# A change to a kernel

A Trainium2 kernel in Tile. Each change is traced through the code before it is run; then its result is given, and at the end why.

## The inputs

From the reference program:

~~~python
D_MODEL = 1024
BATCH = 1
SEQ = 2048
DEPTH = 1
CTX_LEN = 256
GRID_W = 64
RET_HEADS = 4
RET_DK = 128
RET_DV = 128
RET_CHUNK = 128
RET_W = RET_HEADS * RET_DV
RET_SCALE = RET_DK ** -0.5
ATT_HEADS = 8
ATT_KV_HEADS = 2
ATT_GROUP = ATT_HEADS // ATT_KV_HEADS
ATT_HD = 64
ATT_W = ATT_HEADS * ATT_HD
ATT_SCALE = ATT_HD ** -0.5
Q_BLOCK = 128
MIX_W = RET_W + ATT_W
D_FF = 4 * D_MODEL
ROPE_BASE = 10000.0
EPS = 1e-6
RQ_OFF = 0
RK_OFF = RQ_OFF + RET_HEADS * RET_DK
RV_OFF = RK_OFF + RET_HEADS * RET_DK
RG_OFF = RV_OFF + RET_W
AQ_OFF = RG_OFF + RET_W
AK_OFF = AQ_OFF + ATT_W
AV_OFF = AK_OFF + ATT_KV_HEADS * ATT_HD
D_IN = AV_OFF + ATT_KV_HEADS * ATT_HD
SPLIT_IDX = [RK_OFF, RV_OFF, RG_OFF, AQ_OFF, AK_OFF, AV_OFF]
kernel_name = "hybrid_retention_gqa_dit_layer"
_drawn_inputs = setup_inputs
def setup_inputs(seed: int = 0) -> dict:
    key = jax.random.key(seed)
    ks = jax.random.split(key, 17)
    f32 = jnp.float32
    nrm = lambda k, shape, s: jax.random.normal(k, shape, f32) * s
    base_rate = -(5.0 + jnp.arange(RET_HEADS, dtype=f32)) * np.float32(np.log(2.0))
    return {
        "x": nrm(ks[0], (BATCH, SEQ, D_MODEL), 1.0),
        "c": nrm(ks[1], (BATCH, D_MODEL), 1.0),
        "ctx": nrm(ks[2], (BATCH, CTX_LEN, D_MODEL), 1.0),
        "c_ctx": nrm(ks[3], (D_MODEL,), 1.0),
        "w_mod": nrm(ks[4], (DEPTH, D_MODEL, 6 * D_MODEL), 0.01),
        "b_mod": nrm(ks[5], (DEPTH, 6 * D_MODEL), 0.02),
        "norm1_g": 1.0 + nrm(ks[6], (DEPTH, D_MODEL), 0.02),
        "norm2_g": 1.0 + nrm(ks[7], (DEPTH, D_MODEL), 0.02),
        "w_in": nrm(ks[8], (DEPTH, D_MODEL, D_IN), D_MODEL ** -0.5),
        "w_out": nrm(ks[9], (DEPTH, MIX_W, D_MODEL), MIX_W ** -0.5),
        "ret_log_rate": base_rate[None, None, :] + nrm(ks[10], (DEPTH, 2, RET_HEADS), 0.05),
        "ret_gn_g": 1.0 + nrm(ks[11], (DEPTH, RET_W), 0.02),
        "q_norm_g": 1.0 + nrm(ks[12], (DEPTH, ATT_HD), 0.02),
        "k_norm_g": 1.0 + nrm(ks[13], (DEPTH, ATT_HD), 0.02),
        "w_ff1": nrm(ks[14], (DEPTH, D_MODEL, D_FF), D_MODEL ** -0.5),
        "w_ff2": nrm(ks[15], (DEPTH, D_FF, D_MODEL), D_FF ** -0.5),
        "final_norm_g": 1.0 + nrm(ks[16], (D_MODEL,), 0.02),
    }
def setup_inputs(seed=0):
    import zlib
    import numpy as np
    out = dict(_drawn_inputs(seed))
    spreads = {}
    factors = {'ctx': 4.538,
     'c_ctx': 7.475,
     'norm1_g': 8.0,
     'norm2_g': 8.0,
     'ret_gn_g': 8.0,
     'q_norm_g': 8.0,
     'k_norm_g': 8.0,
     'final_norm_g': 2.86}
    for name, (base, spread) in spreads.items():
        noise = np.random.default_rng([zlib.crc32(name.encode()), seed]).standard_normal(out[name].shape)
        drawn = base * np.exp(spread * noise) if base else spread * noise
        out[name] = jnp.asarray(drawn.astype(out[name].dtype))
    for name, factor in factors.items():
        out[name] = (out[name] * factor).astype(out[name].dtype)
    return out
~~~

## The kernel

This version passes the check below. Parts that the changes do not touch are left out, as marked.

~~~python
import math
from contextlib import ExitStack
import numpy as np
import concourse.bass as bass
import concourse.tile as tile
from concourse import mybir
from concourse._compat import with_exitstack
from concourse.masks import make_identity
F32 = mybir.dt.float32
F32R = mybir.dt.float32r
F16 = mybir.dt.float16
BF16 = mybir.dt.bfloat16
# ... lines 13 to 15 left out
AX = mybir.AxisListType
PSUM = bass.MemoryType.PSUM
DRAM = bass.MemoryType.DRAM
P = 128
D = 1024
KT = D // P
SEQ = 2048
CTX = 256
NT = SEQ // P
# ... lines 25 to 28 left out
HD = 64
DFF = 4096
EPS = 1e-6
# ... lines 32 to 36 left out
C_RQ, C_RK, C_RV, C_RG, C_AQ, C_AKV = 0, 512, 1024, 1536, 2048, 2560
# ... lines 38 to 42 left out
def layer_kernel(ctx: ExitStack, tc: tile.TileContext, a: dict, out: bass.AP):
    nc = tc.nc
    mm = nc.tensor.matmul
    const = ctx.enter_context(tc.tile_pool(name="const", bufs=1, reuse_waits="tile"))
# ... lines 47 to 49 left out
    def split(hi, lo, src, eng=None):
        nc.scalar.activation(hi, src, AF.Copy)
        (eng or nc.vector).tensor_tensor(lo, src, f32(hi), op=ALU.subtract)
    def split16(hi, lo, src, eng=None):
        nc.scalar.activation(hi, src, AF.Copy)
        (eng or nc.vector).tensor_tensor(lo, src, hi, op=ALU.subtract)
    half = const.tile([P, 8], F32, name="half")
    nc.gpsimd.memset(half, -0.5)
    def rsqrt(pool, src, n, scale, tag):
        v, y = (pool.tile([P, 8], F32, name=f"r{x}_{tag}", tag=f"r{x}")[:, :n] for x in "vy")
        nc.gpsimd.tensor_scalar(v, src, scale, EPS, op0=ALU.mult, op1=ALU.add)
        nc.gpsimd.tensor_tensor(y, v, half[:, :n], op=ALU.pow)
        return y
    def scratch(name, n, shape, dtype=F32):
        return [dram.tile(shape, dtype, name=f"{name}{i}", tag=f"{name}{i}") for i in range(n)]
    rk_d = scratch("rk", NK, [P, 512])
    rv_d = scratch("rv", NK, [P, 512])
    rg_d = scratch("rg", NT, [P, 512])
    aq_d = scratch("aq", NT, [P, 2, 4, P], F16)
    qt_d = scratch("qt", NT, [P, 512])
    kt_d = scratch("kt", NT, [P, 512])
    av_d = dram.tile([P, 2, NK, HD], F32, name="av", tag="av")
    sf_d = scratch("sf", NT, [P, 512])
    vm_d = dram.tile([P], F32, name="vm", tag="vm")
    sm_d = dram.tile([P, 6], F32, name="smd", tag="smd")
# ... lines 75 to 81 stand in the diff
    s1 = const.tile([P, 2, KT], F32, name="s1")
    a2 = const.tile([P, KT], F32, name="a2")
    s2 = const.tile([P, KT], F32, name="s2")
# ... lines 85 to 91 stand in the diff
        nc.vector.tensor_scalar_max(x, x, 1e-15)
        nc.vector.tensor_single_scalar(x.bitcast(I32), x.bitcast(I32), 0x7F800000, op=ALU.bitwise_and)
    keep = ctx.enter_context(ExitStack())
    kp = keep.enter_context(tc.tile_pool(name="kp", bufs=1, reuse_waits="tile"))
    ks = kp.tile([P, 2, NK * P], F16, name="ks")
    wv = kp.tile([P, 2, NK, VW + 1], F16, name="wv")
# ... lines 98 to 101 left out
    class Group:
        def __init__(self, n, t, g):
            self.n, self.t, self.g = n, t, g
            self.p, self.hi, self.lo, self.s, self.m = {}, {}, {}, {}, {}
        def load(self, pool=None, tag="qr", bufs=4):
            self.qr = (pool or qp).tile([P, 2, 4, P], F16, name="qr", tag=tag, bufs=bufs)
# ... lines 108 to 124 left out
        def maximum(self, i):
            h, r = i // 9, i % 9
            m = self.m.pop(i)
            if r < 8:
                src, dst = m, self.nm[:, h, r // 4, r % 4 : r % 4 + 1]
            else:
                src, dst = m.rearrange("p (e k) -> p e k", e=2), self.nm[:, h, :, 4]
# ... lines 132 to 137 left out
        def turn(self):
# ... lines 139 to 143 left out
        def rows2(self):
            lo = self.qr[96:, 1]
# ... lines 146 to 156 left out
        def cast(self, j):
            hi = self.hi[j] = pp.tile([P, 2, 512], F16, name="phi", tag="phi")
            nc.scalar.activation(hi, self.p[j], AF.Copy)
        def low(self, j, i=None):
            if i in (None, 0):
                self.lo[j] = pp.tile([P, 2, 512], F16, name="plo", tag="plo")
            lo, p, hi = self.lo[j], self.p[j], self.hi[j]
# ... lines 164 to 167 left out
        def values(self, j):
# ... lines 169 to 172 left out
            hi, lo = self.hi.pop(j), self.lo.pop(j)
# ... lines 174 to 188 left out
        def combine(self, ats):
            if self.g == 0:
                ats[self.t] = room_tile("ma")
            at = ats[self.t][:, 4 * HD * self.g : 4 * HD * (self.g + 1)]
# ... lines 193 to 197 left out
    with ExitStack() as st:
        xp = st.enter_context(tc.tile_pool(name="xp", bufs=4, reuse_waits="tile"))
        tp = st.enter_context(tc.tile_pool(name="tp", bufs=2, reuse_waits="tile"))
        hp = st.enter_context(tc.tile_pool(name="hp", bufs=6, reuse_waits="tile"))
        wp = st.enter_context(tc.tile_pool(name="wp", bufs=6, reuse_waits="tile"))
        sg = st.enter_context(tc.tile_pool(name="sg", bufs=3, reuse_waits="tile"))
        op = st.enter_context(tc.tile_pool(name="op", bufs=2, reuse_waits="tile"))
        sm = st.enter_context(tc.tile_pool(name="sm", bufs=3, reuse_waits="tile"))
        one = st.enter_context(tc.tile_pool(name="one", bufs=1, reuse_waits="tile"))
        psM = st.enter_context(tc.tile_pool(name="psM", bufs=1, space=PSUM, reuse_waits="tile"))
        psT = st.enter_context(tc.tile_pool(name="psT", bufs=2, space=PSUM, reuse_waits="tile"))
        psO = st.enter_context(tc.tile_pool(name="psO", bufs=5, space=PSUM, reuse_waits="tile"))
# ... lines 210 to 226 left out
            def __init__(self, q, b):
                self.q, self.w = q, {}
                self.b = b[:, q % 2 * self.W : (q % 2 + 1) * self.W]
# ... lines 230 to 267 left out
            def add(i, k):
                w = x.pop((i, k))
                if k == 0:
                    x["acc"] = one.tile([P, 512], F32, name="macc", tag="mb")
                for r in range(2):
                    c, acc = cc[:, k + r, :1], x["acc"]
                    if k + r == 0:
                        nc.vector.tensor_scalar_mul(acc, w[:, r], c)
                    else:
                        nc.vector.scalar_tensor_tensor(acc, w[:, r], c, acc, op0=ALU.mult, op1=ALU.add)
                if (i, k) != (1, KT - 2):
                    load(*((i, k + 2) if k + 2 < KT else (1, 0)))
# ... lines 280 to 282 left out
                    x["ps"] = psM.tile([P, 512], F32, name="mps", tag="mps")
# ... lines 284 to 314 left out
            ss = sm.tile([P, k], F32, name="ss", tag=f"ss{k}", bufs=2)
# ... lines 316 to 319 left out
                junk = tp.tile([P, D], BF16, name="junk", tag="junk", bufs=1)
# ... lines 321 to 356 left out
            hi = wp.tile([P, 2, 512], F32R, name="whi", tag="whi")
            lo = wp.tile([P, 2, 512], F32R, name="wlo", tag="wlo")
# ... lines 359 to 362 left out
        g2 = one.tile([P, 2, 2, HD], F32, name="g2")
# ... lines 364 to 380 left out
            t1 = op.tile([P, 512], F32, name="t1", tag="t1")
            t2 = op.tile([P, 512], F32, name="t2", tag="t2")
# ... lines 383 to 409 left out
        later = []
        def post(col, kind, i, ps):
# ... lines 412 to 419 left out
                y = op.tile([P, 512], F32, name="ys", tag="ys")
# ... lines 421 to 446 left out
                y = op.tile([P, 512], F32, name="ys", tag="ys")
# ... lines 448 to 457 left out
                y = op.tile([P, 512], F32, name="ys", tag="ys")
# ... lines 459 to 472 left out
            else:
# ... lines 474 to 489 left out
                def turn(kn=kn):
# ... lines 491 to 495 left out
        def value_parts():
# ... lines 497 to 513 left out
            def scale():
# ... lines 515 to 539 left out
        def ff_scales():
            x = {}
            def spread():
                w = xp.tile([P, D], F32, name="fs", tag="x", bufs=6)
# ... lines 544 to 558 left out
            def scales():
                b = x["b"] = sm.tile([P, 16], F32, name="fsb", tag="fsb", bufs=1)
                nc.vector.tensor_reduce(
                    b[:, 10:16], x["m"].rearrange("p (q a) -> p a q", a=6), axis=AX.X, op=ALU.max
                )
                nc.vector.tensor_copy(b[:, :4], b[:, 10:14])
                w1, w2, ma, ms, h, c = (b[:, i : i + 1] for i in range(6))
                nc.vector.scalar_tensor_tensor(h, ma, 32.0, ms, op0=ALU.mult, op1=ALU.add)
                nc.vector.tensor_scalar_mul(h, h, 1.001)
                nc.vector.tensor_tensor(c, ma, ms, op=ALU.add)
                nc.vector.scalar_tensor_tensor(c, w1, 1025.0, c, op0=ALU.mult, op1=ALU.mult)
                for v in (w1, w2, h, c):
                    binade(v)
                nc.vector.reciprocal(b[:, 6:7], h)
                nc.vector.tensor_scalar_mul(b[:, 6:7], b[:, 6:7], 4096.0)
                for v in (a2, s2):
                    nc.vector.tensor_scalar_mul(v, v, b[:, 6:7])
                nc.vector.reciprocal(sc1, w1)
                nc.vector.tensor_scalar_mul(sc1, sc1, 4096.0)
                nc.vector.reciprocal(b[:, 7:8], c)
# ... lines 579 to 593 stand in the diff
                nc.vector.tensor_reduce(m, g, axis=AX.X, op=ALU.max, apply_absolute_value=True)
                for v in (w, y, m):
                    binade(v)
                nc.vector.tensor_scalar_mul(y, y, 2.0**-10)
                nc.vector.tensor_tensor(gns[:, 0:1], y, y, op=ALU.mult)
# ... lines 599 to 602 left out
                nc.vector.reciprocal(t, sco)
                for i, v in enumerate((y, inv)):
                    h = xp.tile([P, D], F32, name="fh", tag="x", bufs=6)
                    nc.vector.tensor_scalar(h, g, t, v, op0=ALU.mult, op1=ALU.mult)
                    nc.sync.dma_start(g1_d[i].unsqueeze(0), h[:1])
            return [spread, scales, output_scales]
        def decay_tables():
            x = {}
            def load():
                x["rel"] = xp.tile([P, 4, P], F32, name="rel", tag="x", bufs=6)
                nc.sync.dma_start(x["rel"], a["rel"])
                w = x["w"] = xp.tile([P, D], F32, name="dw", tag="x", bufs=6)
                nc.sync.dma_start(w[:, :8], a["ret_log_rate"][0].rearrange("a b -> (a b)").partition_broadcast(P))
                nc.sync.dma_start(w[:, 8:10], a["pos"])
            def rates():
                w = x["w"]
                lr, u, w1, ln, z, zz, lg, big = (w[:, 8 * i : 8 * i + 8] for i in (0, 2, 3, 4, 5, 6, 7, 8))
# ... lines 620 to 648 left out
            def rest():
# ... lines 650 to 667 left out
        def products(ps, h, w, width, ks):
            hi, lo = h
            for k in ks:
                wh, wl = (x[:, k % 2, :width] for x in w[k // 2])
# ... lines 672 to 674 left out
        def start():
# ... lines 676 to 678 left out
            pairs = [load_x(G[i : i + 2]) for i in range(0, len(G), 2)]
            hs, w, begun, raw = new_h(G), [], {}, []
# ... lines 681 to 720 left out
        hs, w, begun = start()
# ... lines 722 to 779 left out
        for fn in later:
            fn()
    attn = ctx.enter_context(ExitStack())
    side = ctx.enter_context(ExitStack())
    def pool(stack, name, bufs=1, **kw):
        return stack.enter_context(tc.tile_pool(name=name, bufs=bufs, reuse_waits="tile", **kw))
# ... lines 786 to 791 left out
    sm = pool(side, "sm2", 3, side="right")
    xp = pool(side, "wx", 2, side="right")
    banks = ctx.enter_context(ExitStack())
# ... lines 795 to 810 left out
    def bank(i, shape=(P, 4, P)):
        return psX.tile(list(shape), F32, name=f"bank{i}", tag=f"bank{i}")
    events = {}
    def on(k, phase, fn, *args):
        events.setdefault((k, phase), []).append((fn, args))
    def run(k, phase):
        for fn, args in events.pop((k, phase), ()):
# ... lines 818 to 823 left out
        while what not in settled:
            link()
    def rsqrt_chain(src, n, scale, tag, chain=chain, eps=EPS):
        v, y = (sm.tile([P, n], F32, name=f"c{x}_{tag}", tag=f"c{x}_{tag}") for x in "vy")
        chain.append(lambda: nc.gpsimd.tensor_scalar(v, src, scale, eps, op0=ALU.mult, op1=ALU.add))
        chain.append(lambda: nc.gpsimd.tensor_tensor(y, v, half[:, :n], op=ALU.pow))
        return y
# ... lines 831 to 868 left out
    def room_tile(tag, dtype=F32, shape=(P, 512)):
        return rp.tile(list(shape), dtype, name=tag, tag=tag, bufs=BUFS.get(tag, 1))
# ... lines 871 to 911 left out
            nc.vector.tensor_tensor(new("at", c), x.pop(("ps", c)), dT, op=ALU.mult)
# ... lines 913 to 944 left out
            nc.gpsimd.tensor_tensor(o, o, x["gate", c], op=ALU.mult)
# ... lines 946 to 988 left out
    rest = []
    def rest_steps(n):
        for _ in range(min(n, len(rest))):
            fn, *args = rest.pop(0)
            fn(*args)
# ... lines 994 to 998 left out
        def fetch(k, n):
            w = xp.tile([P, 2, 512], F32, name="wos", tag="xr", bufs=3)
            src = a["w_out"][0, k * P : (k + 2) * P, n * 512 : (n + 1) * 512]
            nc.sync.dma_start(w, src.rearrange("(k p) n -> p k n", p=P))
            w_[k, n], w_[k + 1, n] = w[:, 0], w[:, 1]
        def gate(k, n):
            g = w_["g", k // 4][:, n * 512 : (n + 1) * 512]
            nc.gpsimd.tensor_tensor(w_[k, n], w_[k, n], g, op=ALU.mult)
        def part(k, n, i):
            c = slice(n * 512, (n + 1) * 512)
            if i == 0:
                nc.scalar.activation(wo[:, k, 0, c], w_[k, n], AF.Copy)
            else:
                nc.vector.tensor_tensor(wo[:, k, 1, c], w_[k, n], wo[:, k, 0, c], op=ALU.subtract)
# ... lines 1013 to 1023 left out
    def output_tile(t, k, last):
# ... lines 1025 to 1032 left out
                nc.tensor.transpose(y["ps"][:, q], src[:, q * P : (q + 1) * P], ident)
        def part(w, i):
            y[w, i] = room_tile(w + "hl"[i], F16, (P, 4, P))
            if i == 0:
                nc.scalar.activation(y[w, 0], y["ps"], AF.Copy)
            else:
                nc.vector.tensor_tensor(y[w, 1], y["ps"], y[w, 0], op=ALU.subtract)
        def product(n, k):
# ... lines 1041 to 1043 left out
            hi, lo = y[w, 0][:, k % 4], y[w, 1][:, k % 4]
            wh, wl = (wo[:, k, i, n * 512 : (n + 1) * 512] for i in range(2))
# ... lines 1046 to 1048 left out
        def add(n):
            c = slice(n * 512, (n + 1) * 512)
            xc = y["x"][:, c]
            nc.vector.scalar_tensor_tensor(xc, y["acc", n], sco, xc, op0=ALU.mult, op1=ALU.add)
        def square(n):
            if n == 0:
                y["ss"] = sm.tile([P, 2], F32, name="ss", tag="ss")
            c = slice(n * 512, (n + 1) * 512)
            junk = xp.tile([P, 512], F32, name="junk", tag="u")
            nc.scalar.activation(junk, y["x"][:, c], AF.Square, accum_out=y["ss"][:, n : n + 1])
        def store_x():
            nc.sync.dma_start(x1_d[t], y["x"])
        def root():
            ss = y["ss"]
# ... lines 1063 to 1071 left out
                nc.tensor.transpose(y["ps"][:, i], y["x"][:, (4 * q + i) * P : (4 * q + i + 1) * P], ident)
# ... lines 1073 to 1075 left out
            nc.vector.tensor_tensor(u, y["ps"], bc(a2[:, s].unsqueeze(2), [P, 4, P]), op=ALU.mult)
# ... lines 1077 to 1092 left out
        for j, at in enumerate(places):
# ... lines 1094 to 1096 left out
        made = k + places[15] + 1
# ... lines 1098 to 1100 left out
        on(made + 1, "late", root)
        on(made + 4, "late", norm)
        if last:
            for q in range(2):
                rest.extend([(f, q) for f in (transpose_x, modulate, shift_, store_h)])
            return made, made + 5
        for q in range(2):
            at = k + (31 if t == 1 else 27) + q
            on(at, "pe", transpose_x, q)
            on(at + 1, "early", modulate, q)
            on(at + 1, "late", shift_, q)
            on(at + 2, "dma", store_h, q)
        return made, at + 3
    halves = [list(range(NT - 1, NT // 2 - 1, -1)), list(range(NT // 2 - 1, -1, -1))]
    def h_pair(hf, j):
        x = {}
        def fetch(g):
            w = xp.tile([P, KT, P], F32, name="hb", tag="hb", bufs=2)
            nc.sync.dma_start(w, h2_d[halves[hf][j + 4 * g]])
            x[f"b1{g + 1}"], x[f"b2{g + 1}"] = w[:, :4], w[:, 4:]
        def add(to, p, q, at=None):
# ... lines 1122 to 1141 stand in the diff
    done = attention()
    retention(24)
    output_weights(44)
    for n, t in enumerate(range(NT - 1, -1, -1)):
        made_at, last = output_tile(t, R0 + 43 + RF * n, n == NT - 1)
        if t in halves[0][4:]:
# ... lines 1148 to 1342 stand in the diff
                run(k, phase)
# ... lines 1344 to 1437 stand in the diff
    def freqs(n):
        return (np.float32(10000.0) ** (-np.arange(n, dtype=f) / f(n))).astype(f)
    ang = (t[:, None] * freqs(64)).astype(f)
    c, s = np.cos(ang).astype(f), np.sin(ang).astype(f)
    ret = np.stack([np.concatenate([c, c], 1), np.concatenate([-s, s], 1)], 1)
    row = np.repeat(np.arange(SEQ // 64, dtype=f), 64)
    col = np.tile(np.arange(64, dtype=f), SEQ // 64)
# ... lines 1445 to 1482 left out
~~~

## The check

Each version is built for the chip and then run in the instruction-level simulator with its race detector on. The run must end, and the outputs must be finite and agree with the reference within bounds. A version can fail by a data race, a semaphore race, a deadlock, NaN or inf, wrong values, a read of memory that it has not written, or a refusal by the build. The simulator fills memory that was never written with NaN and refuses most reads of bytes that still belong to an earlier tile. Tile gives a tile its slot at its first write; tiles of one tag take their slots in the order in which the code first writes them, while other ready work may be reordered; a deadlock over slots is found when the kernel is built.

## Change 1, to the kernel above

~~~diff
--- before.py
+++ after.py
@@ -75,7 +75,9 @@
     g1_d = [dram.tile([D], F32, name=f"g1d{i}", tag=f"g1d{i}") for i in range(2)]
     h2_d = scratch("h2", NT, [P, KT, P])
     x1_d = scratch("x1", NT, [P, D])
-    hf_d = [scratch(f"hf{i}", 7, [P, 2, 4, 512], F16) for i in range(2)]
+    hf_d = scratch("hf", 7, [P, 2, 4, 512], F16)
+    u_d = [scratch(f"u{i}", 2, [4, P, 4, 4, P]) for i in range(4)]
+    wf_d = [scratch(f"wf{i}", 7, [P, 4, 2, 512], F16) for i in range(4)]
     gs_d = dram.tile([D], F32, name="gs", tag="gs")
     gate_d = [dram.tile([D], F32, name=f"gate{r}", tag=f"gate{r}") for r in range(2)]
     a1 = const.tile([P, 2, KT], F32, name="a1")
@@ -85,7 +87,7 @@
     wmx = const.tile([P, 88], F32, name="wmx")
     sc1 = const.tile([P, 1], F32, name="sc1")
     scu = const.tile([P, 1], F32, name="scu")
-    sc2 = const.tile([P, 1], F32, name="sc2")
+    scw = const.tile([P, 1], F32, name="scw")
     gns = const.tile([P, 2], F32, name="gns")
     sco = const.tile([P, 1], F32, name="sco")
     def binade(x):
@@ -579,15 +581,13 @@
                 nc.vector.tensor_scalar_mul(b[:, 7:8], b[:, 7:8], 64.0)
                 nc.vector.tensor_tensor(scu, h, w1, op=ALU.mult)
                 nc.vector.scalar_tensor_tensor(scu, scu, 2.0**-24, b[:, 7:8], op0=ALU.mult, op1=ALU.mult)
-                g, m = x["g", 1], b[:, 8:9]
-                nc.vector.tensor_reduce(m, g, axis=AX.X, op=ALU.max, apply_absolute_value=True)
-                binade(m)
-                nc.vector.scalar_tensor_tensor(w2, m, 2.0, w2, op0=ALU.mult, op1=ALU.mult)
-                nc.vector.reciprocal(m, w2)
-                nc.vector.tensor_scalar(g, g, m, 8192.0, op0=ALU.mult, op1=ALU.mult)
+                nc.vector.reciprocal(scw, w2)
+                nc.vector.tensor_scalar_mul(scw, scw, 4096.0)
+                g, t = x["g", 1], b[:, 8:9]
+                nc.vector.tensor_tensor(t, c, c, op=ALU.mult)
+                nc.vector.tensor_scalar_mul(t, t, 2.0**-24)
+                nc.vector.tensor_scalar(g, g, t, w2, op0=ALU.mult, op1=ALU.mult)
                 nc.sync.dma_start(gs_d.unsqueeze(0), g[:1])
-                nc.vector.tensor_tensor(sc2, c, c, op=ALU.mult)
-                nc.vector.scalar_tensor_tensor(sc2, sc2, 2.0**-25, w2, op0=ALU.mult, op1=ALU.mult)
             def output_scales():
                 b, g = x["b"], x["g", 0]
                 w, y, m, t = (b[:, i : i + 1] for i in (14, 15, 8, 9))
@@ -1122,20 +1122,24 @@
             x[to] = x[at] if at else xp.tile([P, 4, P], F32, name="hs", tag="hu", bufs=3)
             nc.gpsimd.tensor_tensor(x[to], x[p], x[q], op=ALU.subtract)
         def form(i, w):
+            if hf == 1:
+                f = hs[1, i][:, :, :, j * P : (j + 1) * P]
+                split16(f[:, 0], f[:, 1], x[w], nc.gpsimd if i % 2 else nc.vector)
+                return
             f = xp.tile([P, 2, 4, P], F16, name="hp", tag="hp", bufs=2)
             split16(f[:, 0], f[:, 1], x[w], nc.gpsimd)
             x["made"] = i, f
         def store():
             if "made" in x:
                 i, f = x.pop("made")
-                nc.sync.dma_start(hf_d[hf][i][:, :, :, j * P : (j + 1) * P], f)
+                nc.sync.dma_start(hf_d[i][:, :, :, j * P : (j + 1) * P], f)
         steps = [(fetch, 0), (fetch, 1), (add, "t1", "b12", "b11"), (form, 0, "b11"), (add, "t2", "b22", "t1")]
         steps += [(form, 5, "t1"), (add, "t3", "b22", "b12", "b12"), (form, 1, "t2"), (add, "t4", "b21", "t2", "t1")]
         steps += [(form, 3, "b21"), (form, 2, "t3"), (form, 6, "b22"), (form, 4, "t4")]
         def step(fn, *at):
             store()
             fn(*at)
-        return [lambda at=at: step(*at) for at in steps] + [store]
+        return [lambda at=at: step(*at) for at in steps] + [store] * (hf == 0)
     for i in range(3):
         on(18 + i, "begin", more_keys, 0, i)
         on(26 + 4 * i, "late", more_keys, 1, i)
@@ -1148,195 +1152,355 @@
             for i, step in enumerate(h_pair(0, 11 - t)):
                 on(last + (2 + i if i < 2 else 4 + 2 * i), "dma" if i < 2 else "late", step)
     FB = 256
-    NF = FB // P
     NB = DFF // FB
-    NM = NT // 2
-    ff = {}
+    AHEAD = 6
+    ITEMS = [(b, (0,)) for b in range(AHEAD)] + [(b, (0, 1)) for b in range(AHEAD, NB)]
+    ITEMS += [(b, (1,)) for b in range(AHEAD)]
+    PLACE = {b % NB: ((b - AHEAD) // 4, (b - AHEAD) % 4) for b in range(AHEAD, AHEAD + NB)}
+    ff = {"job": 0}
     early_ff = ctx.enter_context(ExitStack())
     late_ff = ctx.enter_context(ExitStack())
+    class Ring:
+        def __init__(self, *slots):
+            self.slots, self.n = [], 0
+            for slot in slots:
+                self.extend(*slot)
+        def extend(self, pool, tag, n):
+            self.slots += [(pool, tag, n)] * n
+            self.n = 0
+        def tile(self, shape, dtype, name):
+            pool, tag, n = self.slots[self.n % len(self.slots)]
+            self.n += 1
+            return pool.tile(list(shape), dtype, name=name, tag=tag, bufs=n)
+    hs = {}
     def open_early():
         attn.close()
         keep.close()
-        ff["h"] = pool(early_ff, "fh", 7)
-        ff["w1"] = pool(early_ff, "fw", 7)
-        ff["r"] = pool(early_ff, "fr")
-        ff["ps1"] = pool(early_ff, "fp1", 4, space=PSUM)
+        ff["h"] = [pool(early_ff, "fh0", 7)]
+        ff["w"] = Ring((pool(early_ff, "fw"), "w", 7))
+        ff["r"] = Ring((pool(early_ff, "fr"), "r", 6))
+        ff["ps"] = Ring((pool(early_ff, "fp1", space=PSUM), "p", 4))
     def open_late():
         room.close()
-        ff["w2"] = pool(late_ff, "fw2", 4, side="right")
-        ff["s"] = pool(late_ff, "fs", 4, side="right")
-        ff["up"] = pool(late_ff, "fq", 6, side="right")
-        ff["a"] = pool(late_ff, "fa", 8, side="right")
-        ff["x"] = pool(late_ff, "fx", 1, side="right")
+        ff["h"].append(pool(late_ff, "fh1", 7, side="right"))
+        ff["w"].extend(pool(late_ff, "fw2", side="right"), "w", 3)
+        ff["r"].extend(pool(late_ff, "fr2", side="right"), "r", 5)
+        ff["ps"].extend(pool(late_ff, "fp2", space=PSUM), "p", 2)
         ff["sm"] = pool(late_ff, "fsm", 2, side="right")
-        ff["ps2"] = [pool(late_ff, "fp2", 2, space=PSUM)]
         one = pool(late_ff, "f1", 1, side="right")
         ff["g2"] = one.tile([P, D], F32, name="g2b")
         nc.sync.dma_start(ff["g2"], gs_d.partition_broadcast(P))
         ff["fg"] = one.tile([P, D], F32, name="fgb")
         nc.sync.dma_start(ff["fg"], a["final_norm_g"].partition_broadcast(P))
-    raw1, w1, w2, hs = {}, {}, {}, {}
-    def fetch_w1(b):
-        f0 = b % NB * FB
+        for i in range(7):
+            hs[1, i] = ff["h"][1].tile([P, 2, 4, 512], F16, name="hf", tag="hf")
+    raw1, w1 = {}, {}
+    def fetch_w1(n):
+        if n >= len(ITEMS):
+            return
+        f0 = ITEMS[n][0] * FB
         for i in range(2):
             w = xp.tile([P, D], F32, name="w1r", tag="xr", bufs=3).rearrange("p (k n) -> p k n", k=4)
             src = a["w_ff1"][0, i * 512 : (i + 1) * 512, f0 : f0 + FB]
             nc.sync.dma_start(w, src.rearrange("(k p) n -> p k n", p=P))
             for j in range(2):
-                raw1[b, f"a{j + 1}{i + 1}"] = w[:, :, j * P : (j + 1) * P]
-    def sum_w1(b, to, x, y, op):
-        s = raw1[b, to] = xp.tile([P, 4, P], F32, name="w1s", tag="w1s", bufs=4)
-        nc.gpsimd.tensor_tensor(s, raw1[b, x], raw1[b, y], op=op)
+                raw1[n, f"a{j + 1}{i + 1}"] = w[:, :, j * P : (j + 1) * P]
+    def sum_w1(n, to, x, y, op):
+        if n < len(ITEMS):
+            s = raw1[n, to] = xp.tile([P, 4, P], F32, name="w1s", tag="w1s", bufs=4)
+            nc.gpsimd.tensor_tensor(s, raw1[n, x], raw1[n, y], op=op)
     SUMS1 = [("s1", "a21", "a22", ALU.add), ("s2", "s1", "a11", ALU.subtract)]
     SUMS1 += [("s3", "a11", "a21", ALU.subtract), ("s4", "a12", "s2", ALU.subtract)]
     FORMS1 = ["a11", "s2", "s3", "a12", "a22", "s1", "s4"]
-    def form_w1(b, i):
-        w = w1[b, i] = ff["w1"].tile([P, 2, 4, P], F16, name="w1f", tag="w1f")
-        src = raw1[b, FORMS1[i]]
-        nc.scalar.activation(w[:, 0], src, AF.Copy, scale=sc1)
-        nc.vector.scalar_tensor_tensor(w[:, 1], src, sc1, w[:, 0], op0=ALU.mult, op1=ALU.subtract)
-    queue2 = [(b, i, n) for b in range(2 * NB) for i in range(NF) for n in range(2)]
-    fetched, made = [], []
-    first2 = {}
-    def fetch_first():
-        for i in range(NF):
-            first2[i] = xp.tile([P, D], F32, name="w2r", tag="hb", bufs=2)
-            nc.sync.dma_start(first2[i], a["w_ff2"][0, i * P : (i + 1) * P, :])
-        for n in range(2):
-            first2["g", n] = xp.tile([P, 512], F32, name="g2h", tag="hu", bufs=3)
-            nc.sync.dma_start(first2["g", n], gs_d[n * 512 : (n + 1) * 512].partition_broadcast(P))
-    def gate_first(i, n):
-        w = first2[i][:, n * 512 : (n + 1) * 512]
-        nc.gpsimd.tensor_tensor(w, w, first2["g", n], op=ALU.mult)
-    def fetch_w2():
-        if len(fetched) < 2 * NF:
-            fetched.append(None)
-        elif len(fetched) < len(queue2):
-            b, i, n = queue2[len(fetched)]
-            f0 = b % NB * FB
-            w = ff["s"].tile([P, 512], F32, name="ws", tag="ws")
-            c = slice(n * 512, (n + 1) * 512)
-            nc.sync.dma_start(w, a["w_ff2"][0, f0 + i * P : f0 + (i + 1) * P, c])
-            fetched.append(w)
-    def make_w2(ahead=2):
-        if len(made) == len(queue2):
-            return
-        while len(fetched) < min(len(made) + 1 + ahead, len(queue2)):
-            fetch_w2()
-        b, i, n = queue2[len(made)]
-        c = slice(n * 512, (n + 1) * 512)
-        w = fetched[len(made)] if b else first2[i][:, c]
-        made.append(None)
-        if n == 0:
-            w2[b, i] = [ff["w2"].tile([P, D], F16, name=f"w2{x}", tag=f"w2{x}") for x in ("hi", "lo")]
-        hi, lo = w2[b, i]
-        if b:
-            nc.gpsimd.tensor_tensor(w, w, ff["g2"][:, c], op=ALU.mult)
-        split16(hi[:, c], lo[:, c], w)
-    def fetch_h(hf, i):
-        h = hs[i] = ff["h"].tile([P, 2, 4, 512], F16, name="hf", tag="hf")
-        nc.sync.dma_start(h, hf_d[hf][i])
-    us, pu = {}, {}
-    accs = []
-    def up_part(b, i, k):
+    def form_w1(n, i):
+        if n < len(ITEMS):
+            w = w1[n, i] = ff["w"].tile([P, 2, 4, P], F16, "w1f")
+            src = raw1.pop((n, FORMS1[i])) if i > 2 else raw1[n, FORMS1[i]]
+            nc.scalar.activation(w[:, 0], src, AF.Copy, scale=sc1)
+            nc.vector.scalar_tensor_tensor(w[:, 1], src, sc1, w[:, 0], op0=ALU.mult, op1=ALU.subtract)
+    def fetch_h(i):
+        h = hs[0, i] = ff["h"][0].tile([P, 2, 4, 512], F16, name="hf", tag="hf")
+        nc.sync.dma_start(h, hf_d[i])
+    pu = {}
+    stores = []
+    def up_part(n, i, hf, k):
         if k == 0:
-            pu[i] = ff["ps1"].tile([P, 512], F32, name="pu", tag="pu")
-        whi, wlo = (w1[b, i][:, x, k] for x in range(2))
-        hi, lo = (hs[i][:, x, k] for x in range(2))
-        mm(pu[i], whi, hi, start=k == 0, stop=False)
-        mm(pu[i], whi, lo, start=False, stop=False)
-        mm(pu[i], wlo, hi, start=False, stop=k == 3)
-    def new_r(name):
-        return ff["r"].tile([P, 512], F32, name=name, tag="v" if name == "v" else "r", bufs=1 if name == "v" else 5)
-    rs = {}
-    def relu(f, tg):
-        r = rs[f, tg]
-        nc.scalar.activation(r, r, AF.Relu, scale=scu)
-        nc.gpsimd.tensor_tensor(r, r, r, op=ALU.mult)
-    def up_split(f, tg):
-        us[f, tg] = [ff["up"].tile([P, 512], F16, name=f"u{x}", tag=f"u{x}") for x in ("hi", "lo")]
-        split16(*us[f, tg], rs.pop((f, tg)))
-    def up_out(i):
-        ps = pu.pop(i)
+            pu[hf, i] = ff["ps"].tile([P, 512], F32, "pu")
+        whi, wlo = (w1[n, i][:, x, k] for x in range(2))
+        hi, lo = (hs[hf, i][:, x, k] for x in range(2))
+        mm(pu[hf, i], whi, hi, start=k == 0, stop=False)
+        mm(pu[hf, i], whi, lo, start=False, stop=False)
+        mm(pu[hf, i], wlo, hi, start=False, stop=k == 3)
+    def up_out(n, i, hf):
+        ps = pu.pop((hf, i))
+        def new_r():
+            return ff["r"].tile([P, 512], F32, "r")
         def add(to, x):
             nc.vector.tensor_tensor(to, ps, x, op=ALU.add)
             return to
+        def done(r, f, tg):
+            nc.scalar.activation(r, r, AF.Relu, scale=scu)
+            nc.gpsimd.tensor_tensor(r, r, r, op=ALU.mult)
+            stores.append((ff["job"], ITEMS[n][0], hf, 2 * tg + f, r))
         if i == 0:
-            pu["v"] = new_r("v")
-            nc.scalar.activation(pu["v"], ps, AF.Copy)
+            pu[hf, "v"] = new_r()
+            nc.scalar.activation(pu[hf, "v"], ps, AF.Copy)
         elif i == 1:
-            pu["q"] = add(new_r("q"), pu["v"])
+            pu[hf, "q"] = add(new_r(), pu[hf, "v"])
         elif i == 2:
-            rs[1, 0] = add(new_r("w"), pu["q"])
+            pu[hf, "w"] = add(new_r(), pu[hf, "q"])
         elif i == 3:
-            rs[0, 0] = add(new_r("r"), pu["v"])
-            relu(0, 0)
+            done(add(new_r(), pu[hf, "v"]), 0, 0)
         elif i == 4:
-            pu["w"] = rs[1, 0]
-            rs[1, 0] = add(new_r("r"), pu["w"])
-            relu(1, 0)
+            done(add(new_r(), pu[hf, "w"]), 1, 0)
         elif i == 5:
-            rs[1, 1] = add(pu["w"], pu["w"])
-            relu(1, 1)
-            add(pu["q"], pu["q"])
+            done(add(pu[hf, "w"], pu[hf, "w"]), 1, 1)
+            add(pu[hf, "q"], pu[hf, "q"])
         elif i == 6:
-            rs[0, 1] = add(pu["q"], pu["q"])
-            relu(0, 1)
-    SPLIT_AFTER = {4: (0, 0), 5: (1, 0), 7: (1, 1), 10: (0, 1)}
-    FORMS_AT = [(0, 0), (1, 0), (3, 0), (5, 0)]
-    def down(b, m, n, acc):
-        c = slice(n * 512, (n + 1) * 512)
-        ps = ff["ps2"][(2 * m + n) // 2 % len(ff["ps2"])].tile([P, 512], F32, name="pd", tag="pd")
-        for f in range(NF):
-            uh, ul = (x[:, m % 4 * P : (m % 4 + 1) * P] for x in us[b, f, m // 4])
-            wh, wl = (x[:, c] for x in w2[b, f])
-            mm(ps, uh, wh, start=f == 0, stop=False)
-            mm(ps, uh, wl, start=False, stop=False)
-            mm(ps, ul, wh, start=False, stop=f == NF - 1)
-        nc.vector.scalar_tensor_tensor(acc[:, c], ps, sc2, acc[:, c], op0=ALU.mult, op1=ALU.add)
-    def load_acc(t):
-        acc = ff["a"].tile([P, D], F32, name="acc", tag="acc")
-        nc.sync.dma_start(acc, x1_d[t])
-        return acc
-    def square(acc, ss):
-        junk = ff["x"].tile([P, D], BF16, name="junk", tag="junk")
-        nc.scalar.activation(junk[:, : acc.shape[1]], acc, AF.Square, accum_out=ss)
-    def finish(t, acc, r, spread=False, c=slice(0, D)):
-        def whole():
-            nc.vector.scalar_tensor_tensor(acc[:, c], acc[:, c], r, ff["fg"][:, c], op0=ALU.mult, op1=ALU.mult)
-        def part():
-            nc.scalar.activation(acc[:, c], acc[:, c], AF.Copy, scale=r)
-            nc.gpsimd.tensor_tensor(acc[:, c], acc[:, c], ff["fg"][:, c], op=ALU.mult)
+            done(add(pu[hf, "q"], pu[hf, "q"]), 0, 1)
+    def store_u():
+        _, b, hf, blk, r = stores.pop(0)
+        rd, slot = PLACE[b]
+        dst = u_d[rd][hf][:, :, blk, slot].rearrange("q p t -> p q t")
+        nc.sync.dma_start(dst, r.rearrange("p (q t) -> p q t", q=4))
+    def w2_steps(b):
+        x = {}
+        rd, slot = PLACE[b]
+        def fetch(f):
+            w = xp.tile([P, D], F32, name="w2r", tag="hb", bufs=2)
+            nc.sync.dma_start(w, a["w_ff2"][0, b * FB + f * P : b * FB + (f + 1) * P, :])
+            x[f"b{f + 1}1"], x[f"b{f + 1}2"] = w[:, :512], w[:, 512:]
+        def add(to, p, q, at=None):
+            x[to] = x[at] if at else xp.tile([P, 512], F32, name="w2s", tag="hu", bufs=3)
+            nc.gpsimd.tensor_tensor(x[to], x[p], x[q], op=ALU.subtract)
+        def form(i, w):
+            f = xp.tile([P, 2, 512], F16, name="w2f", tag="hp", bufs=2)
+            nc.scalar.activation(f[:, 0], x[w], AF.Copy, scale=scw)
+            nc.vector.scalar_tensor_tensor(f[:, 1], x[w], scw, f[:, 0], op0=ALU.mult, op1=ALU.subtract)
+            x["made"] = i, f
         def store():
-            nc.sync.dma_start(out[0, t * P : (t + 1) * P, c], acc[:, c])
-        return [part if spread else whole, store]
+            if "made" in x:
+                i, f = x.pop("made")
+                nc.sync.dma_start(wf_d[rd][i][:, slot], f)
+        steps = [(add, "t1", "b12", "b11"), (form, 0, "b11"), (add, "t2", "b22", "t1")]
+        steps += [(form, 5, "t1"), (add, "t3", "b22", "b12", "b12"), (form, 2, "t2"), (add, "t4", "b21", "t2", "t1")]
+        steps += [(form, 1, "b21"), (form, 3, "t3"), (form, 6, "b22"), (form, 4, "t4")]
+        def step(fn, *at):
+            store()
+            fn(*at)
+        return [lambda f=f: fetch(f) for f in range(2)] + [lambda at=at: step(*at) for at in steps] + [store]
     def prelude(k0):
         on(k0 - 8, "dma", fetch_w1, 0)
         on(k0 - 2, "late", sum_w1, 0, *SUMS1[0])
         on(k0 - 1, "late", sum_w1, 0, *SUMS1[1])
         on(k0, "begin", open_early)
         for i in range(7):
-            on(k0 + i // 2, "dma", fetch_h, 0, i)
+            on(k0 + i // 2, "dma", fetch_h, i)
             on(k0 + 2 + 2 * i, "late", form_w1, 0, i)
         on(k0, "late", sum_w1, 0, *SUMS1[2])
         on(k0 + 3, "late", sum_w1, 0, *SUMS1[3])
         on(k0 + 16, "dma", fetch_w1, 1)
-        on(k0 + 18, "dma", fetch_first)
-        for i in range(NF):
-            for n in range(2):
-                on(k0 + 27 + 2 * i + n, "late", gate_first, i, n)
         for i in range(4):
             for k in range(4):
-                on(k0 + 14 + 4 * i + k, "pe", up_part, 0, i, k)
-            on(k0 + 17 + 4 * i, "late", up_out, i)
-            on(k0 + 24 + 2 * i, "late", sum_w1, 1, *SUMS1[i])
-    def up_split_of(b, f, tg):
-        up_split(f, tg)
-        us[b, f, tg] = us.pop((f, tg))
+                on(k0 + 14 + 4 * i + k, "pe", up_part, 0, i, 0, k)
+            on(k0 + 17 + 4 * i, "late", up_out, 0, i, 0)
+            on(k0 + 20 + 2 * i, "late", sum_w1, 1, *SUMS1[i])
+            on(k0 + 22 + 3 * i, "late", form_w1, 1, i)
     on(made_at + 1, "begin", open_late)
     prelude(done)
     PHASES = ("begin", "scores", "piece", "maximum", "early", "exp", "cast", "low", "chain", "pe", "values")
     PHASES += ("late", "dma")
+    def up_jobs():
+        pairs = [step for j in range(4) for step in h_pair(1, j)]
+        later = [step for b in PLACE for step in w2_steps(b)]
+        owed = 0.0
+        for n, (b, halves_) in enumerate(ITEMS):
+            both = len(halves_) == 2
+            if 1 in halves_:
+                rest_steps(len(rest))
+                while pairs:
+                    pairs.pop(0)()
+            last0 = max(m for m, (_, h) in enumerate(ITEMS) if 0 in h)
+            for i in range(4 if n == 0 else 0, 7):
+                for hf in halves_:
+                    for k in range(4):
+                        up_part(n, i, hf, k)
+                    ff["job"] += 1
+                    while stores and stores[0][0] < ff["job"] - 1:
+                        store_u()
+                    if hf == halves_[-1]:
+                        if n > 0 and i < 4:
+                            sum_w1(n + 1, *SUMS1[i])
+                        if n > 0 or i > 3:
+                            form_w1(n + 1, i)
+                        if i == 4:
+                            fetch_w1(n + 2)
+                    up_out(n, i, hf)
+                    if rest:
+                        rest_steps(2)
+                    elif pairs:
+                        pairs.pop(0)()
+                        if pairs and i % 2:
+                            pairs.pop(0)()
+                    elif later and n > AHEAD - 1:
+                        owed += 1.5
+                        while later and owed >= 1:
+                            owed -= 1
+                            later.pop(0)()
+                    if n == last0 + 1:
+                        fetch_w2(0, i)
+                    if n == len(ITEMS) - 1:
+                        prepare(0, i - 1)
+            if n == len(ITEMS) - 2:
+                assert not later, len(later)
+                for blk in RAW:
+                    fetch_u(0, blk)
+                fetch_y(0)
+        while later:
+            later.pop(0)()
+        while stores:
+            store_u()
+        prepare(0, 6)
+    PAIRS = [(rd, hf, q) for rd in range(4) for hf in range(2) for q in range(4)]
+    RAW = (2, 3, 0, 1)
+    NAMES = ("a11", "a12", "a21", "a22")
+    FORMS2 = ("a11", "a12", "s2", "s3", "a22", "s1", "s4")
+    w2, uf, raw2, ys = {}, {}, {}, {}
+    rings = {}
+    def fetch_w2(rd, i):
+        w = w2[rd, i] = ff["h"][rd % 2].tile([P, 4, 2, 512], F16, name="w2", tag="hf")
+        nc.sync.dma_start(w, wf_d[rd][i])
+    def fetch_u(p, blk):
+        if p < len(PAIRS):
+            rd, hf, q = PAIRS[p]
+            if "raw" not in rings:
+                rings["raw"] = Ring((xp, "w1s", 4), (xp, "hu", 3))
+                rings["sum"] = Ring((xp, "hp", 2), (xp, "u", 2))
+                rings["y"] = Ring((xp, "xr", 3), (xp, "hb", 2))
+            w = raw2[p, NAMES[blk]] = rings["raw"].tile([P, 4, P], F32, "ur")
+            nc.sync.dma_start(w, u_d[rd][hf][q, :, blk])
+    def tiles_of(p):
+        _, hf, q = PAIRS[p]
+        return halves[hf][q], halves[hf][q + 4]
+    def fetch_y(p):
+        if p < len(PAIRS):
+            for g, t in enumerate(tiles_of(p)):
+                y = ys[p, g] = rings["y"].tile([P, D], F32, "y")
+                nc.sync.dma_start(y, x1_d[t])
+    def sum_u(p, to, x, y, op, at=None):
+        s = raw2[p, to] = raw2[p, at] if at else rings["sum"].tile([P, 4, P], F32, "us")
+        nc.gpsimd.tensor_tensor(s, raw2[p, x], raw2[p, y], op=op)
+    def prepare(p, i):
+        if p >= len(PAIRS) or i < 0:
+            return
+        if i == 0:
+            sum_u(p, "s1", "a21", "a22", ALU.add)
+            sum_u(p, "s2", "s1", "a11", ALU.subtract)
+        if i == 1:
+            sum_u(p, "s3", "a11", "a21", ALU.subtract, "a21")
+        if i == 3:
+            sum_u(p, "s4", "a12", "s2", ALU.subtract, "s2")
+        u = uf[p, i] = ff["w"].tile([P, 2, 4, P], F16, "uf")
+        split16(u[:, 0], u[:, 1], raw2[p, FORMS2[i]])
+    def down(p, i):
+        rd = PAIRS[p][0]
+        ps = pu[i] = ff["ps"].tile([P, 512], F32, "pd")
+        u, w = uf.pop((p, i)), w2[rd, i]
+        for b in range(4):
+            mm(ps, u[:, 0, b], w[:, b, 0], start=b == 0, stop=False)
+            mm(ps, u[:, 0, b], w[:, b, 1], start=False, stop=False)
+            mm(ps, u[:, 1, b], w[:, b, 0], start=False, stop=b == 3)
+    xs_ = {}
+    gates = []
+    def down_out(p, i):
+        ps = pu.pop(i)
+        def add(x, to=None):
+            to = to if to is not None else ff["r"].tile([P, 512], F32, "d")
+            nc.vector.tensor_tensor(to, ps, xs_[x], op=ALU.add)
+            return to
+        if i == 0:
+            xs_["x"] = ff["r"].tile([P, 512], F32, "d")
+            nc.scalar.activation(xs_["x"], ps, AF.Copy)
+        elif i == 1:
+            gates.append((p, 0, 0, add("x")))
+        elif i == 2:
+            xs_["u2"] = add("x")
+        elif i == 3:
+            xs_["u3"] = add("u2")
+        elif i == 4:
+            gates.append((p, 1, 0, add("u3")))
+        elif i == 5:
+            gates.append((p, 1, 1, add("u3", xs_["u3"])))
+            add("u2", xs_["u2"])
+        elif i == 6:
+            gates.append((p, 0, 1, add("u2", xs_["u2"])))
+    sums = {}
+    def gate(fast=False):
+        p, g, n, c = gates.pop(0)
+        s = slice(n * 512, (n + 1) * 512)
+        y = ys[p, g][:, s]
+        eng = nc.vector if fast else nc.gpsimd
+        eng.tensor_tensor(c, c, ff["g2"][:, s], op=ALU.mult)
+        eng.tensor_tensor(y, y, c, op=ALU.add)
+        if PAIRS[p][0] < 3:
+            if (g, n) in ((1, 1), (0, 1)):
+                written.append((p, g))
+            return
+        if n == 0:
+            sums[p, g] = ff["sm"].tile([P, 2], F32, name="ss", tag=f"ss{g}")
+        junk = ff["sm"].tile([P, 512], BF16, name="junk", tag="junk", bufs=1)
+        nc.scalar.activation(junk, y, AF.Square, accum_out=sums[p, g][:, n : n + 1])
+        if n == 1:
+            ending(p, g)
+    written = []
+    def write():
+        p, g = written.pop(0)
+        nc.sync.dma_start(x1_d[tiles_of(p)[g]], ys.pop((p, g)))
+    def ending(p, g):
+        ss, y, t = sums.pop((p, g)), ys.pop((p, g)), tiles_of(p)[g]
+        rest.append((lambda: nc.vector.tensor_tensor(ss[:, :1], ss[:, :1], ss[:, 1:], op=ALU.add),))
+        steps = []
+        r = rsqrt_chain(ss[:, :1], 1, 1.0 / D, "e", steps)
+        rest.extend((step,) for step in steps)
+        def whole(c):
+            nc.vector.scalar_tensor_tensor(y[:, c], y[:, c], r, ff["fg"][:, c], op0=ALU.mult, op1=ALU.mult)
+        def store(c):
+            nc.sync.dma_start(out[0, t * P : (t + 1) * P, c], y[:, c])
+        if p == len(PAIRS) - 1:
+            for i in range(2):
+                c = slice(i * 512, (i + 1) * 512)
+                rest.extend([(whole, c), (store, c)])
+        else:
+            c = slice(0, D)
+            rest.extend([(whole, c), (lambda: None,), (store, c)])
+    def down_jobs():
+        for i in range(7):
+            fetch_w2(1, i)
+        for blk in RAW:
+            fetch_u(1, blk)
+        for p, (rd, hf, q) in enumerate(PAIRS):
+            final = p == len(PAIRS) - 1
+            for i in range(7):
+                down(p, i)
+                prepare(p + 1, i)
+                if i in (2, 3, 4, 5):
+                    fetch_u(p + 2, RAW[i - 2])
+                if i == 3:
+                    fetch_y(p + 1)
+                rest_steps(2)
+                while gates and not final:
+                    gate()
+                down_out(p, i)
+                if final:
+                    while gates:
+                        gate(i > 4)
+                if written and i in (1, 2):
+                    write()
+                if (hf, q) == (1, 3) and rd in (0, 1):
+                    fetch_w2(rd + 2, i)
+        while gates:
+            gate(True)
+        rest_steps(len(rest))
     with tc.manual_schedule():
         for k in range(min(events)[0], max(made_at + 1, last) + 1):
             for phase in PHASES:
@@ -1344,94 +1508,8 @@
                 if phase in ("maximum", "low", "late"):
                     link()
         assert not events and not chain
-        def roots(ss, ms):
-            steps = []
-            r = rsqrt_chain(ss[:, ms[0] : ms[-1] + 1], len(ms), 1.0 / D, f"e{len(ms)}", steps)
-            rest.extend((step,) for step in steps)
-            return {m: r[:, i : i + 1] for i, m in enumerate(ms)}
-        def ending(ss, ms):
-            r = roots(ss, ms)
-            def fetch(m):
-                accs[m] = load_acc(halves[1][m])
-            for m in ms:
-                rest.extend((step,) for step in finish(halves[0][m], accs[m], r[m]))
-            rest.extend((lambda: None,) for _ in range(4))
-            rest.extend((fetch, m) for m in ms)
-        def last_ending(ss, m):
-            if m == NM - 1:
-                nc.vector.tensor_tensor(ss[:, m : m + 1], ss[:, m : m + 1], ss[:, m + 1 :], op=ALU.add)
-            ms = {2: range(3), 4: (3, 4), 6: (5, 6), 7: (7,)}[m]
-            r = roots(ss, ms)
-            how = [(i, i == 4, slice(0, D)) for i in ms]
-            c = [slice(i * D // 2, (i + 1) * D // 2) for i in range(2)]
-            if m >= NM - 2:
-                how = [*how[:-1], (m, m < NM - 1, c[0]), (m, False, c[1])]
-            steps = [finish(halves[1][i], accs[i], r[i], spread, c) for i, spread, c in how]
-            rest.extend((step,) for steps in zip(*steps) for step in steps)
-        pairs = [step for j in range(4) for step in h_pair(1, j)]
-        LATE = (6, 7)
-        for i in range(4 * NF):
-            fetch_w2()
-        for b in range(2 * NB):
-            turn, final = b == NB - 1, b == 2 * NB - 1
-            if turn or final:
-                ss = ff["sm"].tile([P, NM + 1], F32, name="ss", tag="ss")
-            jobs = [("up", i) for i in range(7) if b or i > 3]
-            if b:
-                jobs += [("down", b - 1, m, n) for m in LATE for n in range(2)]
-            jobs += [("down", b, m, n) for m in range(NM) for n in range(2) if final or m not in LATE]
-            for i, (what, *at) in enumerate(jobs, 0 if b else 4):
-                if what == "up":
-                    for k in range(4):
-                        up_part(b, i, k)
-                    if b < 2 * NB - 1:
-                        if i < 4:
-                            sum_w1(b + 1, *SUMS1[i])
-                        if i < 3 or b == 0:
-                            form_w1(b + 1, i if b else i - 4)
-                    up_out(i)
-                    if i in SPLIT_AFTER:
-                        up_split_of(b, *SPLIT_AFTER[i])
-                    if b == 0:
-                        accs.extend(load_acc(t) for t in halves[0][2 * i - 8 : 2 * i - 6])
-                        for _ in range(2 if i == 4 else 1):
-                            make_w2(0)
-                    if turn:
-                        fetch_h(1, i)
-                    rest_steps(len(rest) if final else 4 if b else (0, 2, 2)[i - 4])
-                    continue
-                bb, m, n = at
-                if b == 0 and i == 7:
-                    accs.extend(load_acc(t) for t in halves[0][6:])
-                down(bb, m, n, accs[m])
-                if i in SPLIT_AFTER:
-                    up_split_of(b, *SPLIT_AFTER[i])
-                if final and m == NM - 1 and bb == b:
-                    square(accs[m][:, n * 512 : (n + 1) * 512], ss[:, m + n : m + n + 1])
-                if b < 2 * NB - 1 and (m, n) in FORMS_AT and bb == b:
-                    form_w1(b + 1, FORMS_AT.index((m, n)) + 3)
-                if bb == b and (m, n) == (2, 0) and b < 2 * NB - 2:
-                    fetch_w1(b + 2)
-                rest_steps((6 if m <= 5 else 2) if final else 3 if b else 1)
-                if pairs and b and n == 0:
-                    pairs.pop(0)()
-                if n == 1 and (b == NB and bb < b or turn and bb == b):
-                    square(accs[m], ss[:, m : m + 1])
-                    if m % 2:
-                        ending(ss, (m - 1, m))
-                if n == 0 or bb < b:
-                    continue
-                if m in (1, 2, 3, 4):
-                    make_w2()
-                if final and m < NM - 1:
-                    square(accs[m], ss[:, m : m + 1])
-                if final and m in (2, 4, 6, 7):
-                    last_ending(ss, m)
-            if b == 0:
-                banks.close()
-                ff["ps2"].append(pool(late_ff, "fp3", 2, space=PSUM))
-        assert not pairs
-        rest_steps(len(rest))
+        up_jobs()
+        down_jobs()
 def _constants():
     f = np.float32
     t = np.arange(SEQ, dtype=f)
~~~

### Trace

1. Hunks in order.
 - `hf_d` covers only half 0. New DRAM scratch `u_d` and `wf_d` is added.
 - `sc2` becomes `scw`, and the scale algebra changes.
 - `h_pair` for half 1 writes `hs[1, i]` in SBUF.
 - `Ring` pools replace fixed pools: `w` 7+3, `r` 6+5, `ps` 4+2, `h` 7 and 7.
 - `ITEMS`/`PLACE` reorder the up products. `w2_steps` forms seven W2 combinations.
 - `down` becomes a seven-product scheme over 32 `PAIRS`. Rings `raw`, `sum` and `y` reuse xp tags.
 - The old main loop and `banks.close()` go.

2. Are the scales consistent? h carries 4096/h and w1 carries 4096/w1. `scu` = h·w1·2^-24·64/c, so u carries 4096/c². W2 carries 4096/w2. The product carries 2^24/(c²·w2), and `g` is multiplied by c²·2^-24 and w2, which is the inverse. fp16 range: binade rounds down, so W2 is below 8192 and its four-term sums below 32768; u is below 128² = 16384, and s1, s2, s4 stay within 32768. No overflow.

3. Is the down algebra right? The W index is 0:b11, 1:b21, 2:t2, 3:t3, 4:t4=b21−t2, 5:t1, 6:b22, against `FORMS2` a11, a12, s2, s3, a22, s1, s4. `down_out` gives c11=P0+P1, u2=P0+P2, u3=u2+P3, c21=u3+P4, c22=u3+P5, c12=u2+P5+P6. That is Winograd's scheme. `blk = 2*tg+f` matches `NAMES`. Closed.

4. Are `u_d` and `wf_d` written before they are read? `PLACE` puts blocks 6–9 in round 0, 10–13 in 1, 14, 15, 0, 1 in 2, and 2–5 in 3. `later` holds 16·14 = 224 steps. From n=6 they go at 1.5 per job: 140 jobs through n=15, so all are done in n=17, before `assert not later` at the end of n=20. `fetch_w2(0, i)` comes at n=16, after the first 56 steps. `store_u` drains before `down_jobs`. Tile orders these DRAM tiles.

5. PSUM: `p` has 4+2 banks, and the old code had 4+2 beside `banks`, so the pools fit. Each accumulation starts with `start=` on its own bank and ends with one stop, and GpSimd reads only SBUF results. Fine.

6. Ring `w`: 7 tiles are live for an item. `form_w1(n+1, i)` follows the last read of `w1[n, i]`. The prelude's `form_w1(1, 3)` at k0+31 follows k0+29. In `down`, `prepare(p+1, i)` follows `down(p, i)`. Ring `r`: 10 positions per two-half item over 11 slots; q1' reuses q0's slot at i=1, hf1, after its store at the next item's i=0, hf0. Both close in code order.

7. Ring `raw`: seven slots, four per pair. The fourth fetch (i=5) takes the slot of the previous a21, whose last read is form 3 at i=3. Ring `sum` takes two per pair, and s4 sits in s2. Both close.

8. Space: left 56+14+12 = 82 KiB; late 56+6+10+8+1 = 81; xp tags xr 12, hb 8, hu 6, hp 4, w1s 8, u 4 = 42. That makes 205 KiB against about 208, with const and sm2 partly left out. The old late side was 78, so growth is about 3 KiB. No full total can be formed.

9. Ring `y`: `Ring((xp, "xr", 3), (xp, "hb", 2))`, two tiles per pair, so y(p,g) has position 2p+g modulo 5; 0–2 are xr and 3–4 are hb. `fetch_y(p + 1)` stands at i=3, before `rest_steps(2)`. For rounds 0–2, `write()` at i=1 and i=2 stores the previous pair first. At i=3 there is room.

10. Does round 3 (p=24..31) still free them in time? There `write` is not used; `ending` queues six steps (sum, two chain steps, whole, none, store). c22 of p−1 is gated at its i=6, so `ending(p-1, 1)` starts then. c12 is gated at iteration p, i=0, after that step's `rest_steps(2)`, so `ending(p-1, 0)` is queued behind four leftover steps. Draining two per step: i=1 chain and whole of g=1; i=2 none and its store; i=3 sum and chain of g=0; i=4 chain and whole; i=5 none and store. So y(p−1, 0) is live at the i=3 fetch.

11. Do the tags leave a slot anyway? Position 2(p+1)+1 equals 2(p−1) modulo 5, exactly y(p−1, 0)'s slot.
 - Iteration 25: y(24,0) is at 48→3 and y(24,1) at 49→4, both hb; the freed one serves.
 - Iteration 26: y(25,·) is at 50→0 and 51→1, both xr; serves.
 - Iteration 27: y(26,0) at 52→2 is xr and y(26,1) at 53→3 is hb. y(27,0) at 54→4 is hb and y(27,1) at 55→0 is xr. The fetch wants y(28,0) at 56→1 xr and y(28,1) at 57→2 xr. Live in xr: y(26,0), y(27,1), y(28,0), which is three of three. The fourth needs y(26,0) released.
 - Iteration 28 repeats it in hb: y(27,0), y(29,0) and y(29,1) on two slots.

12. Who releases y(26,0)? Its store `nc.sync.dma_start(out[...], y[:, c])` at iteration 27, i=5, issued later on the same sync queue as the waiting `nc.sync.dma_start(y, x1_d[t])`. A queue held by the load never reaches the store. Could the scheduler move the store ahead? It does not depend on y(28,1), so free reordering would dissolve the cycle. The jobs, however, run under `with tc.manual_schedule():`, whose name and the hand-placed events point to code order being kept. The removed `ending` put each accumulator reload after its store in code order; the new loop does not here.

13. The remaining end is brief: p=31 fetches nothing, `rest_steps(len(rest))` finishes, and the last pair's halves are stored. No other unwritten name is met.

14. Ranking: the slot cycle at iteration 27 is fixed by counting and is certain if code order is kept; the space sum is a lesser risk. The forecast is a deadlock over the xr slots, found at build, with doubt over how far the manual schedule may move the store.

Verdict before the run: it deadlocks (chance of passing: 34 in 100).

### Result

The version deadlocked.

~~~text
DeadlockException: Deadlock detected!
Tile y_30536 (needed by I-30537, InstDMACopy from kernel.py::1389) is waiting for a slot of tag 'xr' of pool 'wx' (bufs=3); all of that tag's slots are held by y_30184, y_30361, y_30534.
Tile pd_30765 (needed by I-30766, InstMatmult from kernel.py::1410) is waiting for a slot of tag 'p' of pool 'fp1' (bufs=4); all of that tag's slots are held by pd_30613, pd_30643, pd_30717, pd_30739.
If the tiles on a line above must be live at the same time, raise bufs= for their tag or give some of them another tag.
  line 1557, in kernel: with tile.TileContext(nc, schedule_with_timeline_sim=True) as tc:
~~~

## Trying a fix

Steps 11 and 12 found this: `y_30536` is y(28,1), and `y_30184`, `y_30361` and `y_30534` are y(26,0), y(27,1) and y(28,0) on the 3 slots of `xr`. The `pd` line follows from the held sync queue. The fetch has to stand after the store.

~~~diff
--- before.py
+++ after.py
@@ -1486,5 +1486,5 @@
                 if i in (2, 3, 4, 5):
                     fetch_u(p + 2, RAW[i - 2])
-                if i == 3:
+                if i == 6:
                     fetch_y(p + 1)
                 rest_steps(2)
~~~

In round 3 the store of y(p-1, 0) is issued at i=5, so the fetch at i=6 finds only y(p, 0) and y(p, 1) live. Four consecutive ring positions need at most three `xr` and two `hb` slots, which also closes iteration 28. The new tiles are first used at i=2 of the next pair (at i=1 if it is the final one). No space is added. Wrong values, which the deadlock may have hidden, remain the main risk. Chance of passing: 80 in 100.

The patched version passed the check.

The run confirms that `fetch_y(p + 1)` at i=6 ends the deadlock, with values in bounds and no refusal over space; the patched version was not run on a chip. It cures the fault. It gives up three steps of the load's lead over its first use. By the count, placing the fetch after `rest_steps(2)` at i=5 would serve too, though no run tested that. Which `y` tiles the ids name was inferred from the count.

## Why change 1 failed

A tile takes its slot at its first write, and a tag's tiles are first written in code order, so a load that needs a slot must stand after the store that frees it when both go out on `nc.sync` and neither is moved. The order of first writes comes from the check's rules; that the store was not moved ahead is what the failing run showed. Before the change, `ending` queued each accumulator's reload behind its store.

On a chip. The build stops while the instructions are being ordered, so no program exists and nothing reaches a chip.

The trace in hindsight. Steps 9 to 12 decided it, and they hold: the ring positions, the six-entry queue, and the fetch at i=3 before the store at i=5. In step 1 the listing of `h` among the `Ring` pools is wrong, since `ff["h"]` is a plain list of two pools. Step 12 rested on a guess that `manual_schedule` keeps code order; the runs bear it out for this pair of transfers only. Step 8 lacked the left-out pools and formed no full total; the patch adds no tile and the patched version builds, so space was no fault. The second message line, on tag `p`, was not foreseen.

To carry over. When a ring of slots spans pairs and releases sit in a drip-fed queue, count, per tag and iteration, which tiles are live at each fetch and whether the releasing store stands earlier in code.
